# A change to a kernel

A Trainium2 kernel in raw Bass. Each change is traced through the code before it is run; then its result is given, and at the end why.

## The inputs

From the reference program:

~~~python
D_MODEL = 1024
BATCH = 1
SEQ = 256
DEPTH = 1
GRID_W = 64
CTX_LEN = 256
D_MIX = D_MODEL
HEAD_DIM = 64
RW_W = D_MIX // 4
RW_H = RW_W // HEAD_DIM
RW_DH = HEAD_DIM
RW_LW = 64
RW_LA = 64
RW_LG = 128
NA_W = D_MIX // 2
NA_H = NA_W // HEAD_DIM
NA_KR = 8
NA_KC = 16
SC_W = D_MIX - RW_W - NA_W
SC_K = 3
PEER_H = 8
PEER_NKEYS = 128
PEER_N = PEER_NKEYS * PEER_NKEYS
PEER_DQ = 256
PEER_TOPK = 16
PEER_CHUNK = 128
NORM_EPS = 1e-6
GN_EPS = 64e-5
NEG_INF = -1e30
IN_SPLITS = (RW_W, RW_W, RW_W, 2 * RW_LW, 2 * RW_LA, RW_LG, NA_W, NA_W, NA_W, SC_W, SC_W, SC_W)
D_IN = sum(IN_SPLITS)
DEPTH_2 = 4
N_MIXERS = 3
Q_BLK = 128
EPS = 1e-6
NEG = -1e30
FORCE = 1e4
NSA_HEADS = 16
NSA_DK = 64
NSA_KV = 4
NSA_REP = NSA_HEADS // NSA_KV
CMP_LEN = 32
CMP_STRIDE = 16
CMP_HID = 256
SEL_LEN = 64
SEL_TOPK = 16
WIN = 512
NSA_QW = NSA_HEADS * NSA_DK
NSA_KVW = NSA_KV * NSA_DK
NSA_IN = NSA_QW + 6 * NSA_KVW + 3 * NSA_HEADS
SB_HEADS = 16
SB_DH = D_MODEL // SB_HEADS
DIFF_HEADS = 8
D_FF = 2816
def setup_inputs(seed=0):
    out = dict(first_inputs(seed))
    for name, value in second_inputs(seed + 1).items():
        if name != "x":
            out[name + "_2"] = value
    return out
def setup_inputs(seed=0):
    import zlib
    import numpy as np
    out = dict(_drawn_inputs(seed))
    spreads = {}
    factors = {'norm1_g': 5.956,
     'norm2_g': 62.832,
     'rw_w_up': 61.401,
     'rw_a0': 64.0,
     'rw_k_k': 200.0,
     'rw_k_a': 64.0,
     'rw_lnx_g': 200.0,
     'na_rpb': 64.0,
     'diff_subln_g_2': 46.849,
     'rw_w0': 7.281,
     'rw_a_up': 3.614}
    for name, (base, spread) in spreads.items():
        noise = np.random.default_rng([zlib.crc32(name.encode()), seed]).standard_normal(out[name].shape)
        drawn = base * np.exp(spread * noise) if base else spread * noise
        out[name] = jnp.asarray(drawn.astype(out[name].dtype))
    for name, factor in factors.items():
        out[name] = (out[name] * factor).astype(out[name].dtype)
    return out
~~~

## The kernel

This version passes the check below. Parts that the changes do not touch are left out, as marked.

~~~python
from contextlib import ExitStack, contextmanager
import numpy as np
import concourse.bass as bass
from concourse import mybir
F32 = mybir.dt.float32
F32R = mybir.dt.float32r
U32 = mybir.dt.uint32
ALU = mybir.AluOpType
ACT = mybir.ActivationFunctionType
AX = mybir.AxisListType
P = 128
D = 1024
KD = D // P
T = 256
# ... lines 15 to 26 left out
NEG = -1e30
# ... lines 28 to 50 left out
        self.sem = sem
        self.base = 0
    def at(self, n):
        return self.base + n
# ... lines 55 to 58 left out
        self.sem = sem
# ... lines 60 to 78 left out
class Core:
# ... lines 80 to 143 left out
    def split_hi(self, act, n, turn=0):
        self.w_wait(act, n, turn)
        act.wait_ge(self.w_used, turn * W_SLOTS + (n - S_SLOTS + 1))
        act.activation(self.w_halves(n)[0], self.w_item(n), ACT.Copy).then_inc(self.hi_made, 1)
# ... lines 148 to 164 left out
    def split_to(self, take, ahead=S_AHEAD):
        to = min(self.w_taken + take + ahead, self.w_stream.shape[0])
        return range(self.split_issued, max(to, self.split_issued))
# ... lines 168 to 199 left out
def put(eng, is_act, out, in_, scale=1.0):
    if is_act:
        return eng.activation(out, in_, ACT.Copy, scale=scale)
    return eng.tensor_scalar(out, in_, scale, None, ALU.mult)
def in_three(pe, out, stationary, moving, start, stop):
    pe.matmul(out, stationary[0], moving[0], start=start, stop=False)
    pe.matmul(out, stationary[0], moving[1], start=False, stop=False)
    return pe.matmul(out, stationary[1], moving[0], start=False, stop=stop)
# ... lines 208 to 212 left out
        last = dve.scalar_tensor_tensor(out=core.gain[:, s, :], in0=cols[:, s, 1, :], scalar=1.0,
                                        in1=core.norm_pre[:, layer, s, :], op0=ALU.add, op1=ALU.mult)
# ... lines 215 to 218 left out
class Tail:
    def __init__(self, core, ctx, post, pre, order, room=None):
        self.core, self.post, self.pre, self.order = core, post, pre, order
# ... lines 222 to 238 left out
        core = self.core
# ... lines 240 to 251 left out
        core = self.core
# ... lines 253 to 260 left out
        core = self.core
        per = 2 if self.pre is None else 3
# ... lines 263 to 273 left out
        core = self.core
        act.preload_act_table_set("sqrt_and_others")
        seen = [0] * TT
        for i, (t, half) in enumerate(self.order if self.n_post else ()):
# ... lines 278 to 295 left out
        core = self.core
# ... lines 297 to 304 left out
        core = self.core
# ... lines 306 to 310 left out
        core = self.core
# ... lines 312 to 314 left out
        for i, (t, half) in enumerate(self.order if self.n_post else ()):
# ... lines 316 to 330 left out
        core = self.core
# ... lines 332 to 335 left out
        for half in range(2):
# ... lines 337 to 340 left out
        core = self.core
# ... lines 342 to 347 left out
        core = self.core
        per = 2 if self.pre is None else 3
# ... lines 350 to 363 left out
        core, done = self.core, self.core.dve_steps.done
# ... lines 365 to 371 left out
        core = self.core
        row = core.ones_r[:, 0:1]
# ... lines 374 to 376 left out
    def tensor(self, pe, warm=WARM):
        core = self.core
# ... lines 379 to 385 left out
        for t in range(TT):
            for k in range(KD):
                if k % 4 == 0:
                    pe.wait_ge(self.xn_made.sem, self.xn_made.at(2 * t + k // 4 + 1))
                last = pe.transpose(core.y[:, k // 2, (k % 2) * T + t * P:(k % 2) * T + (t + 1) * P],
                                    self.xn[:, t, k * P:(k + 1) * P], core.ident[:])
# ... lines 392 to 438 left out
    core.split_issued = splits.stop
# ... lines 440 to 442 left out
def ffn_stage(core, mod_part, post, pre):
# ... lines 444 to 465 left out
    with ExitStack() as ctx:
# ... lines 467 to 481 left out
        def _(sp):
# ... lines 483 to 491 left out
            for m in range(core.w_issued, w_to):
                core.load_w(sp, m)
                pair, off = divmod(m - first - 8, 3)
# ... lines 495 to 497 left out
                elif off == 0 and 0 <= pair < (n_mod - A_SLOTS) // 2:
                    for n in range(a0 + A_SLOTS + 2 * pair, a0 + A_SLOTS + 2 * pair + 2):
# ... lines 500 to 515 left out
        def _(pe):
# ... lines 517 to 568 left out
            if n_mod:
                pe.wait_ge(gated.sem, gated.at(1))
                pe.transpose(core.ps[0:n_gates, 2, 0:P], gate_cols, core.ident[:]).then_inc(turned.sem, 1)
# ... lines 572 to 576 left out
        def _(act):
# ... lines 578 to 602 left out
            if n_mod:
                act.wait_ge(turned.sem, turned.at(1))
                act.activation(gate_rows[:], core.ps[0:n_gates, 2, 0:P], ACT.Copy).then_inc(kept.sem, 1)
# ... lines 606 to 657 left out
    core.split_issued = splits.stop
def projections(core, items, units, side=None, split=True, ahead=S_AHEAD, tables=(), led=0, consts=(), beside=None):
# ... lines 660 to 733 left out
    core.split_issued = splits.stop if split else core.split_issued
# ... lines 735 to 737 left out
def across(core, src, item, out, scale=1.0):
    def half(m):
        return (P, lambda w, h, k: w[:, k, m * P:(m + 1) * P], lambda w, h, k: h[:, k, :])
    return (item, [half(0), half(1)], src,
            lambda eng, is_act, bank: put(eng, is_act, out, bank.rearrange("p (m n) -> p m n", m=2), scale))
def along(core, src, item, out, cols=WN):
    def half(t):
        return (P, lambda w, h, k: h[:, k, t * P:(t + 1) * P], lambda w, h, k: w[:, k, :])
    return (item, [half(0), half(1)], src,
            lambda eng, is_act, bank: put(eng, is_act, out,
                                          bank.rearrange("p (t n) -> p t n", t=TT)[:, :, 0:cols]))
def across_twice(core, src, item, out):
    item, halves, _, _ = across(core, src, item, None)
    def copies(eng, is_act, bank):
        pairs = bank.rearrange("p (m n) -> p m n", m=2)
# ... lines 753 to 762 left out
def out_projection(core, src, ahead=S_AHEAD, post=None, pre=None, room=None):
# ... lines 764 to 769 left out
    with ExitStack() as ctx:
# ... lines 771 to 796 left out
        def _(act):
            for k in range(0, KD, 2):
                act.activation(hi[:, k:k + 2, :], src[:, k:k + 2, :], ACT.Copy).then_inc(hi_made.sem, 1)
# ... lines 800 to 818 left out
    lo_made.passed(KD // 2)
    if tail:
        tail.passed()
    core.split_issued = splits.stop
LOGITS = 2 * BANK
L_BUFS = 3
HALVES = (slice(0, DH), slice(DH, 2 * DH))
SCORES_AHEAD = 2
def attention(core, ctx, mixer, split=True):
    nc = core.nc
    scored, logits = core.semaphore_of("at_scored"), core.semaphore_of("at_logits")
    raised, weighed = core.semaphore_of("at_raised"), core.semaphore_of("at_weighed")
    turned, copied = core.semaphore_of("at_turned"), core.semaphore_of("at_copied")
    valued, out = core.semaphore_of("at_valued"), core.semaphore_of("at_out")
    primed = core.semaphore_of("at_primed")
    tables = core.semaphore_of("tables_in")
    splits = core.split_to(0) if split else range(0)
    n_pairs, ways = mixer.pairs, mixer.value_ways
    with ExitStack() as inner:
        L = core.sb(inner, "logits", [P, L_BUFS, mixer.width])
        pT = core.sb(inner, "probs_T", [P, 2, mixer.turned_width])
        mx = core.sb(inner, "maxima", [P, L_BUFS, 6])
        sums = core.sb(inner, "sums", [P, L_BUFS, 6])
        block = inner.enter_context(nc.Block())
        @block.sync
        def _(sp):
            core.issue_w(sp, 0)
        @block.tensor
        def _(pe):
            def score(p):
                if p >= mixer.score_bufs:
                    pe.wait_ge(logits.sem, logits.at(p - mixer.score_bufs + 1))
                for last in mixer.score(pe, p):
                    last.then_inc(scored.sem, 1)
            def turn(p):
                if mixer.weighs:
                    pe.wait_ge(weighed.sem, weighed.at(p + 1))
                else:
                    pe.wait_ge(raised.sem, raised.at(p + 1))
                if p >= mixer.turn_bufs:
                    pe.wait_ge(copied.sem, copied.at(p - mixer.turn_bufs + 1))
                if mixer.turns_in_out and p >= 2:
                    pe.wait_ge(out.sem, out.at(p - 1))
# ... lines 862 to 869 stand in the diff
                score(p)
            for p in range(n_pairs):
                if p + SCORES_AHEAD < n_pairs:
                    score(p + SCORES_AHEAD)
                if p >= 1:
                    value(p - 1)
                turn(p)
            value(n_pairs - 1)
        @block.gpsimd
        def _(pool):
            for n in splits:
                core.split_lo(pool, n)
            mixer.beside(pool)
        @block.scalar
        def _(act):
            for n in splits:
                core.split_hi(act, n)
            if not mixer.primes:
                act.preload_act_table_set("exp_and_others")
            mixer.prepare_act(act)
            def prime(p):
                act.wait_ge(scored.sem, scored.at(2 * (p + 1)))
                if p >= 2:
                    act.wait_ge(logits.sem, logits.at(p - 1))
                mixer.prime(act, p).then_inc(primed.sem, 1)
            def exps(p):
                act.wait_ge(logits.sem, logits.at(p + 1))
                b = p % L_BUFS
                mixer.exps(act, p, L[:, b, :], mx[:, b, :], sums[:, b, :]).then_inc(raised.sem, 1)
            def copy(p):
                act.wait_ge(turned.sem, turned.at(p + 1))
                if p >= 2:
                    act.wait_ge(valued.sem, valued.at(ways * (p - 1)))
                mixer.copies(act, p, pT[:, p % 2, :]).then_inc(copied.sem, 1)
            def copy_out(p):
                act.wait_ge(valued.sem, valued.at(ways * (p + 1)))
                mixer.out(act, p).then_inc(out.sem, 1)
            if mixer.primes:
                act.preload_act_table_set("natural_log_exp_and_others")
                prime(0)
            for p in range(n_pairs + 2):
                if mixer.primes and p + 1 < n_pairs:
                    prime(p + 1)
                if p < n_pairs:
# ... lines 914 to 920 stand in the diff
            def logit(p):
                dve.wait_ge(scored.sem, scored.at(2 * (p + 1)))
                if p >= L_BUFS:
                    dve.wait_ge(turned.sem, turned.at(p - L_BUFS + 1))
                if mixer.primes:
                    dve.wait_ge(primed.sem, primed.at(p + 1))
                b = p % L_BUFS
                mixer.logits(dve, p, L[:, b, :], mx[:, b, :]).then_inc(logits.sem, 1)
            def weigh(p):
                dve.wait_ge(raised.sem, raised.at(p + 1))
                b = p % L_BUFS
                mixer.weigh(dve, p, L[:, b, :], sums[:, b, :]).then_inc(weighed.sem, 1)
# ... lines 933 to 944 stand in the diff
    for s in (logits, raised, turned, copied, out):
        s.passed(n_pairs)
    if mixer.weighs:
        weighed.passed(n_pairs)
    if mixer.primes:
        primed.passed(n_pairs)
    tables.passed(16 * mixer.tables)
def causal(t):
    return (t + 1) * P
def alibi(core, h, t):
    return core.alibi[:, h, T - causal(t):T]
class Pairs:
# ... lines 957 to 966 stand in the diff
        return pair, t, slice(t * P, (t + 1) * P), causal(t)
    def bank(self, p, half):
        return self.core.ps[:, 2 * (p % self.score_bufs) + half, :]
    def out_bank(self, p):
        return self.core.ps[:, 6 + p % 2, 0:P]
    def prepare(self, dve, L):
        pass
    def prepare_act(self, act):
        pass
    def beside(self, pool):
        pass
    def finish_maxima(self, dve, mx, last):
        self.core.dve_steps.done(dve, last)
        return dve.tensor_scalar(mx, mx, -1.0, None, ALU.mult)
class NSA(Pairs):
    tables = 1
    turns_in_out = True
    score_bufs = 1
    turn_bufs = 1
    pairs = NSA_HEADS // 2 * TT
    cmp_at = 4 * T
    width = 4 * T + DH
    turned_width = 2 * BANK + P
    def __init__(self, core, ctx):
        self.core = core
        self.qT = core.sb(ctx, "qT", [P, KD, T])
        self.ksT = core.sb(ctx, "ksT", [P, NSA_KV, T])
        self.kwT = core.sb(ctx, "kwT", [P, NSA_KV, T])
        self.vs = core.sb(ctx, "vs", [P, TT, NSA_KV * DH])
        self.vw = core.sb(ctx, "vw", [P, TT, NSA_KV * DH])
        self.gate = core.sb(ctx, "gate", [P, TT, 3 * NSA_HEADS])
        self.kcmpT = core.sb(ctx, "kcmpT", [P, NSA_KV, N_CMP])
        self.vcmp = core.sb(ctx, "vcmp", [DH, NSA_KV, 2 * DH])
        self.oT = core.sb(ctx, "oT", [P, KD, T])
    def prepare(self, dve, L):
        self.core.dve_steps.done(dve, dve.memset(L[:, :, self.cmp_at:], 0.0))
        tables = self.core.semaphore_of("attention_tables")
        dve.wait_ge(tables.sem, tables.at(32))
    def cmp(self, L, half):
        return L[:, self.cmp_at + half * CMP_ROWS:self.cmp_at + half * CMP_ROWS + N_CMP]
    def score(self, pe, p):
        pair, t, tok, n = self.at(p)
        g = pair // 2
        for i, keys in enumerate((self.ksT, self.kwT)):
            for half, part in enumerate(HALVES):
                pe.matmul(self.bank(p, half)[:, i * T:i * T + n], self.qT[part, pair, tok], keys[part, g, 0:n],
                          start=True, stop=True)
        return [pe.matmul(self.core.ps[:, 2 + half, 0:N_CMP], self.qT[part, pair, tok], self.kcmpT[part, g, :],
                          start=True, stop=True) for half, part in enumerate(HALVES)]
    def logits(self, dve, p, L, mx):
        core = self.core
        pair, t, _, n = self.at(p)
        for half in range(2):
            h = 2 * pair + half
            for i in range(2):
                c = (2 * half + i) * T
                dve.tensor_tensor_reduce(L[:, c:c + n], self.bank(p, half)[:, i * T:i * T + n], alibi(core, h, t),
# ... lines 1024 to 1029 left out
        for half in range(2):
# ... lines 1031 to 1036 left out
    def weigh(self, dve, p, L, sums):
        core = self.core
        pair, t, _, n = self.at(p)
        core.dve_steps.done(dve, dve.reciprocal(sums, sums))
        core.dve_steps.done(dve, dve.tensor_tensor(sums, sums, self.gate[:, t, 6 * pair:6 * pair + 6], ALU.mult))
# ... lines 1042 to 1044 left out
        for half in range(2):
# ... lines 1046 to 1049 left out
    def turn(self, pe, p, L):
        core = self.core
        _, t, _, _ = self.at(p)
        for half in range(2):
            for i in range(2):
                for j in range(t + 1):
                    c = (2 * half + i) * T + j * P
                    to = (i * (t + 1) + j) * P
                    pe.transpose(core.ps[:, 4 + half, to:to + P], L[:, c:c + P], core.ident[:])
        rows = CMP_ROWS + N_CMP
        return pe.transpose(core.ps[0:rows, 6 + p % 2, P:2 * P], L[:, self.cmp_at:self.cmp_at + rows], core.ident[:])
    def copies(self, act, p, pT):
        core = self.core
        _, t, _, _ = self.at(p)
        m = 2 * (t + 1) * P
        act.activation(pT[:, 0:2 * BANK].rearrange("p (a n) -> p a n", a=2)[:, :, 0:m], core.ps[:, 4:6, 0:m], ACT.Copy)
        rows = CMP_ROWS + N_CMP
        return act.activation(pT[0:rows, 2 * BANK:], core.ps[0:rows, 6 + p % 2, P:2 * P], ACT.Copy)
    def value(self, pe, p, pT):
        pair, t, _, _ = self.at(p)
        g = pair // 2
        O = self.out_bank(p)
        rows = CMP_ROWS + N_CMP
        pe.matmul(O, self.vcmp[0:rows, g, :], pT[0:rows, 2 * BANK:], start=True, stop=False)
        lasts = [None, None]
        for i, v in enumerate((self.vs, self.vw)):
            for j in range(t + 1):
                for half, part in enumerate(HALVES):
                    at = half * BANK + (i * (t + 1) + j) * P
                    lasts[half] = pe.matmul(O[part], v[:, j, g * DH:(g + 1) * DH], pT[:, at:at + P], start=False,
                                            stop=(i == 1 and j == t))
        return lasts
    def out(self, act, p):
        pair, _, tok, _ = self.at(p)
        return act.activation(self.oT[:, pair, tok], self.out_bank(p), ACT.Copy)
class Diff(Pairs):
# ... lines 1086 to 1091 left out
        self.core = core
# ... lines 1093 to 1105 left out
    def at(self, p):
        t, h = divmod(p, DIFF_HEADS)
        return h, t, slice(t * P, (t + 1) * P), causal(t)
# ... lines 1109 to 1124 left out
    def score(self, pe, p):
        h, _, tok, n = self.at(p)
        return [pe.matmul(self.bank(p, half)[:, 0:n], self.qT[part, h, tok], self.kT[part, h, 0:n],
                          start=True, stop=True) for half, part in enumerate(HALVES)]
    def logits(self, dve, p, L, mx):
        core = self.core
        h, t, _, n = self.at(p)
        for half in range(2):
            last = dve.tensor_tensor_reduce(L[:, half * T:half * T + n], self.bank(p, half)[:, 0:n],
                                            alibi(core, 2 * h + 1, t), 1.0, -3e38, ALU.add, ALU.max,
                                            mx[:, half:half + 1])
        return self.finish_maxima(dve, mx[:, 0:2], last)
    def exps(self, act, p, L, mx, sums):
        _, _, _, n = self.at(p)
        for half in range(2):
            part = L[:, half * T:half * T + n]
            last = act.activation(part, part, ACT.Exp, bias=mx[:, half:half + 1], accum_out=sums[:, half:half + 1])
        return last
    def weigh(self, dve, p, L, sums):
        core = self.core
        _, _, _, n = self.at(p)
        if p == 0:
            self.finish_lam(dve)
        core.dve_steps.done(dve, dve.reciprocal(sums[:, 0:2], sums[:, 0:2]))
        core.dve_steps.done(dve, dve.tensor_tensor(sums[:, 1:2], sums[:, 1:2], self.lam[:], ALU.mult))
        core.dve_steps.done(dve, dve.tensor_scalar(L[:, T:T + n], L[:, T:T + n], sums[:, 1:2], None, ALU.mult))
        return dve.scalar_tensor_tensor(out=L[:, 0:n], in0=L[:, 0:n], scalar=sums[:, 0:1], in1=L[:, T:T + n],
                                        op0=ALU.mult, op1=ALU.subtract)
    def turn(self, pe, p, L):
        core = self.core
        _, t, _, _ = self.at(p)
        for j in range(t + 1):
            last = pe.transpose(core.ps[:, 4 + p % 2, j * P:(j + 1) * P], L[:, j * P:(j + 1) * P], core.ident[:])
        return last
    def copies(self, act, p, pT):
        _, _, _, n = self.at(p)
        return act.activation(pT[:, 0:n], self.core.ps[:, 4 + p % 2, 0:n], ACT.Copy)
    def value(self, pe, p, pT):
        h, t, _, _ = self.at(p)
        for j in range(t + 1):
            last = pe.matmul(self.out_bank(p), pT[:, j * P:(j + 1) * P], self.v[:, j, h * P:(h + 1) * P],
                             start=(j == 0), stop=(j == t))
        return [last]
    def out(self, act, p):
        h, t, _, _ = self.at(p)
        act.activation(self.sq[:, t, h * P:(h + 1) * P], self.out_bank(p), ACT.Square, accum_out=self.ss[:, t, h:h + 1])
        return act.activation(self.o[:, t, h * P:(h + 1) * P], self.out_bank(p), ACT.Copy)
class Stick(Pairs):
# ... lines 1173 to 1178 stand in the diff
    turned_width = 2 * T
    def __init__(self, core, ctx):
        self.core = core
        self.qT = core.sb(ctx, "qT", [P, KD, T])
        self.kT = core.sb(ctx, "kT", [P, KD, T])
        self.v = core.sb(ctx, "v", [P, TT, D])
        self.oT = core.sb(ctx, "oT", [P, KD, T])
# ... lines 1186 to 1193 stand in the diff
        if p == 0:
            loaded = self.core.semaphore_of("tables_in")
            pe.wait_ge(loaded.sem, loaded.at(16 * self.tables))
        for half, part in enumerate(HALVES):
            pe.matmul(self.bank(p, half)[:, 0:n], self.qT[part, pair, tok], self.kT[part, pair, 0:n],
                      start=True, stop=False)
        return [pe.matmul(self.bank(p, half)[:, tok], self.core.ident[:], self.after[:], start=False, stop=True)
                for half in range(2)]
    def prime(self, act, p):
        _, _, _, n = self.at(p)
        soft = self.soft[:, p % 2, :, 0:n]
        steps = self.core.act_steps
        steps.done(act, act.activation(soft, self.scores_of(p, n), ACT.Abs))
        steps.done(act, act.activation(soft, soft, ACT.Exp, scale=-1.0))
        return act.activation(soft, soft, ACT.Ln, bias=1.0)
    def logits(self, dve, p, L, mx):
        core = self.core
        _, _, _, n = self.at(p)
        soft, scan = self.soft[:, p % 2, :, 0:n], self.scan[:, :, 0:n]
        L = L.rearrange("p (a n) -> p a n", a=2)
        S = self.scores_of(p, n)
        steps = core.dve_steps
        steps.done(dve, dve.scalar_tensor_tensor(out=soft, in0=S, scalar=0.0, in1=soft, op0=ALU.max, op1=ALU.add))
        for half in range(2):
            last = dve.tensor_tensor_scan(backwards(scan[:, half, :]), backwards(soft[:, half, :]),
                                          backwards(soft[:, half, :]), 0.0, ALU.add, ALU.bypass)
        steps.done(dve, last)
        return dve.tensor_tensor(L[:, :, 0:n], S, scan, ALU.subtract)
    def exps(self, act, p, L, mx, sums):
        _, _, _, n = self.at(p)
        both = L.rearrange("p (a n) -> p a n", a=2)[:, :, 0:n]
        return act.activation(both, both, ACT.Exp)
    def turn(self, pe, p, L):
        core = self.core
        _, t, _, _ = self.at(p)
# ... lines 1229 to 1240 stand in the diff
        lasts = [None, None]
        for j in range(t + 1):
            for half, part in enumerate(HALVES):
                h = 2 * pair + half
                at = (half * (t + 1) + j) * P
# ... lines 1246 to 1254 stand in the diff
    hT = core.h_split
    with ExitStack() as ctx:
        n = NSA(core, ctx)
        core.alibi = core.sb(ctx, "alibi", [P, NSA_HEADS, T])
        with ExitStack() as early:
            srcT = [core.sb(early, f"cmp_src{i}", [P, NSA_KV, T]) for i in range(2)]
            units = [across(core, hT, i, n.qT[:, 2 * i:2 * i + 2, :], DH ** -0.5) for i in range(4)]
            for i in range(2):
                units += [across_twice(core, hT, 4 + i, srcT[i][:])]
            for i, dst in enumerate((n.ksT, n.kwT)):
                units += [across_twice(core, hT, 6 + i, dst[:])]
            units += [along(core, hT, 8, n.vs[:]), along(core, hT, 9, n.vw[:]),
                      along(core, hT, 10, n.gate[:], 3 * NSA_HEADS)]
            pe_col = core.sb(early, "cmp_pe", [P, 2, CMP_LEN // 2])
            w2 = core.sb(early, "cmp_w2", [P, 2, 2, DH])
            consts = core.semaphore_of("cmp_consts")
            blk = core.sb(early, "cmp_blk", [P, 2, CMP_LEN // 2, NSA_KV * N_CMP])
            def blocks(dve, u, copied):
                if u not in BLOCKS_BEHIND:
                    return
                piece = BLOCKS_BEHIND.index(u)
                if piece == 0:
                    for by in range(2):
                        dve.wait_ge(copied[by].sem, copied[by].at(KEY_UNIT // 2 + 1))
                    dve.wait_ge(consts.sem, consts.at(32))
                build_blocks(dve, blk, srcT, pe_col, 0, range(*BLOCK_PIECES[piece:piece + 2]))
            projections(core, NSA_PROJ, units, ahead=0, tables=[(core.alibi[:], "alibi")], led=LEAD,
                        consts=[(pe_col[:], core.io["cmp_pe"][j], consts), (w2[:], core.io["cmp_w2"][j], consts)],
                        beside=blocks)
            core.next_whole(4)
            compress(core, n, blk, w2, srcT, pe_col)
        attention(core, ctx, n)
        out_projection(core, n.oT, 1, 1, 2, tail_room(core.alibi, n.ksT))
KEY_UNIT = 4
BLOCKS_BEHIND = (KEY_UNIT + 1, KEY_UNIT + 3, KEY_UNIT + 5)
BLOCK_PIECES = (0, 5, 10, CMP_LEN // 2)
def build_blocks(dve, blk, srcT, pe_col, i, taps):
    for c in taps:
        for up in range(2):
            part = slice(up * DH, (up + 1) * DH)
            t0 = 2 * c + up
            src = srcT[i][part, :, t0:t0 + (N_CMP - 1) * CMP_STRIDE + 1:CMP_STRIDE]
            dst = blk[part, i, c, :].rearrange("p (g n) -> p g n", g=NSA_KV)
            last = dve.tensor_scalar(dst, src, pe_col[part, i, c:c + 1], None, ALU.add)
    return last
def compress(core, n, blk, w2, srcT, pe_col):
# ... lines 1301 to 1307 left out
    with ExitStack() as ctx:
        hT = flat(n.oT)[:, 0:4 * nb].rearrange("p (i m n) -> p i m n", i=2, m=2)
# ... lines 1310 to 1372 left out
    core.split_issued = splits.stop
# ... lines 1374 to 1377 left out
def stick_stage(core):
    with ExitStack() as ctx:
# ... lines 1380 to 1383 left out
        projections(core, 12, units, tables=[(n.after[:], "after")], led=LEAD)
        attention(core, ctx, n)
        out_projection(core, n.oT, 1, 1, 2, [flat(n.qT), flat(n.kT), flat(n.v)])
def diff_stage(core, layer):
# ... lines 1388 to 1393 left out
    with ExitStack() as ctx:
        n = Diff(core, ctx, lam_init)
        core.alibi = core.sb(ctx, "alibi", [P, NSA_HEADS, T])
# ... lines 1397 to 1401 left out
        projections(core, 12, units, tables=[(core.alibi[:], "alibi")], led=LEAD,
                    consts=[(n.lam_in[:].rearrange("p n d -> p (n d)"), lam_dram.partition_broadcast(P), consts),
                            (g[:], core.io["subln_g"], consts)])
        attention(core, ctx, n)
        oT = n.qT
        with ExitStack() as inner:
# ... lines 1408 to 1420 left out
            def _(act):
# ... lines 1422 to 1425 left out
                for k in range(0, KD, 2):
                    act.wait_ge(turned.sem, turned.at(k // 2 + 1))
                    act.activation(oT[:, k:k + 2, :], core.ps[:, k // 2, :].rearrange("p (k n) -> p k n", k=2),
                                   ACT.Copy, scale=g[:, 0:1])
            @block.tensor
            def _(pe):
                for t in range(TT):
                    pe.wait_ge(normed.sem, normed.at(t + 1))
                    for k in range(KD):
                        last = pe.transpose(core.ps[:, k // 2, (k % 2) * T + t * P:(k % 2) * T + (t + 1) * P],
                                            sq[:, t, k * P:(k + 1) * P], core.ident[:])
                        if t == TT - 1 and k % 2:
                            last.then_inc(turned.sem, 1)
        out_projection(core, oT, 1, 1, 2, tail_room(core.alibi, n.kT))
# ... lines 1440 to 1447 left out
        core.mod_cols = core.sb(ctx, "mod_cols", [P, 6 * KD])
        core.ones_r = core.sb(ctx, "ones_r", [P, P], F32R)
        core.cmp_bias = core.sb(ctx, "cmp_bias", [P, NSA_HEADS, TT, N_CMP])
        core.cmp_valid = core.sb(ctx, "cmp_valid", [P, TT, N_CMP])
# ... lines 1452 to 1488 left out
def attention_tables():
# ... lines 1490 to 1502 left out
    after = np.where(np.arange(P)[None, :] < q, np.float32(0.0), np.float32(NEG))
    return {"alibi": alibi, "cmp_bias": cmp_bias, "cmp_valid": cmp_valid, "after": after,
            "ident": np.eye(P, dtype=np.float32)}
# ... lines 1506 to 1598 left out
def rw_tile_stage(core, rw, a, t, mods):
# ... lines 1600 to 1606 left out
    with ExitStack() as ctx:
# ... lines 1608 to 1635 left out
        tok = slice(t * P, (t + 1) * P)
# ... lines 1637 to 1648 left out
        def _(act):
# ... lines 1650 to 1662 left out
            for i in range(n_ch):
                act.wait_ge(s["turn1"].sem, s["turn1"].at(i + 1))
                act.activation(chT[:, i, :, :], core.ps[:, 4 + i, :].rearrange("p (h n) -> p h n", h=RW_H),
                               ACT.Copy).then_inc(s["turn1_out"].sem, 1)
            for d in range(2):
                act.wait_ge(w["cv"][d].sem, w["cv"][d].at(2))
                act.activation(kc[:, 1, :, d, :], half(6 + d, 0), ACT.Copy).then_inc(w["cv_out"][d].sem, 1)
            for level in range(1, LEVELS):
                for d in range(2):
                    act.wait_ge(w["lvl_z"][d].sem, w["lvl_z"][d].at(2 * level + 2))
                    act.activation(lvl(d, 2), half(4 * d, 0), ACT.Copy).then_inc(w["lvl_z_out"][d].sem, 1)
            for d in range(2):
                act.wait_ge(w["mg"][d].sem, w["mg"][d].at(2))
                act.activation(mg[:, d, :, :], core.ps[:, 4 * d + 2, :].rearrange("p (h n) -> p h n", h=RW_H),
                               ACT.Copy, scale=-1.0).then_inc(w["mg_out"][d].sem, 1)
        @block.vector
        def _(dve):
# ... lines 1680 to 1747 left out
            for d in range(2):
                dve.wait_ge(w["maps"][d].sem, w["maps"][d].at(2))
                for c in range(2):
                    n = place_of(t, c, d)
                    eye = core.ident[part(d), d * DH:(d + 1) * DH]
# ... lines 1753 to 1755 left out
                if is_x:
                    x = t - TT
                    for c in range(2):
                        bank, at = map_bank(d, c)
                        ch = slice(c * CHUNK, (c + 1) * CHUNK)
                        dve.tensor_tensor(rw.qT[part(d), x, :, ch], heads(core.ps[part(d), bank, at:at + RW_W]),
# ... lines 1762 to 1769 left out
        def _(pe):
            for i in range(2):
                for d in range(2):
                    last = pe.matmul(core.ps[:, d, i * RW_W:(i + 1) * RW_W], a.waT[part(d), i, tok],
# ... lines 1774 to 1787 left out
            for i in range(n_ch):
                for h in range(RW_H):
                    src = kc[:, 0, h, :, :] if i == 0 else bx[:, i - 1, h, :, :]
                    last = pe.transpose(core.ps[:, 4 + i, h * P:(h + 1) * P], src.rearrange("p d n -> p (d n)"),
                                        core.ident[:])
# ... lines 1793 to 1838 left out
            for d in range(2):
                pe.wait_ge(w["mg_out"][d].sem, w["mg_out"][d].at(1))
                if is_x:
                    for h in range(RW_H):
                        for c in range(2):
                            ch = slice(c * CHUNK, (c + 1) * CHUNK)
                            bank, at = map_bank(d, c)
                            pe.matmul(core.ps[part(d), bank, at + h * DH:at + (h + 1) * DH], mg[ch, d, h, 0:DH],
# ... lines 1847 to 1883 left out
def rw_chain_stage(core, rw, m):
# ... lines 1885 to 1893 left out
    with nc.Block() as block:
# ... lines 1895 to 1905 left out
        def _(act):
            act.wait_ge(chunks.sem, chunks.at(1))
            act.activation(m.turned[:, 0, :], core.y[0:in_rest, 0, 0:P], ACT.Copy).then_inc(kept_rows.sem, 1)
            act.activation(m.turned[0:in_all - in_rest, 1, :], core.y[0:in_all - in_rest, 0, P:2 * P],
                           ACT.Copy).then_inc(kept_rows.sem, 1)
        @block.tensor
        def _(pe):
            pe.transpose(core.y[0:in_rest, 0, 0:P], m.cols[:].rearrange("p v k -> p (v k)"), core.ident[:])
            pe.transpose(core.y[0:in_all - in_rest, 0, P:2 * P], core.gate_cols[:].rearrange("p v k -> p (v k)"),
                         core.ident[:]).then_inc(chunks.sem, 1)
# ... lines 1916 to 1956 left out
def rw_output_stage(core, rw, a, outT):
# ... lines 1958 to 1963 left out
    with ExitStack() as ctx:
# ... lines 1965 to 1973 left out
        def _(act):
# ... lines 1975 to 1978 left out
            act.activation(outT[:, 0:2, :], core.ps[:, 1, :].rearrange("p (k n) -> p k n", k=2), ACT.Copy)
        @block.tensor
        def _(pe):
# ... lines 1982 to 1988 left out
            for k in range(2):
                for x in range(TT):
                    last = pe.transpose(core.ps[:, 1, k * T + x * P:k * T + (x + 1) * P],
                                        rw.y[:, x, k * P:(k + 1) * P], core.ident[:])
# ... lines 1993 to 2027 left out
def opening_stage(core, m, cond_rows, hT, hcT, xn, xc, rows, loads):
# ... lines 2029 to 2031 left out
    consts, rows_in = core.semaphore_of("mod1_consts"), core.semaphore_of("cond_rows_in")
# ... lines 2033 to 2038 left out
    with ExitStack() as ctx:
# ... lines 2040 to 2043 left out
        sums = core.sb(ctx, "mod_sums", [P, 2, 2 * KD])
        block = ctx.enter_context(nc.Block())
        @block.sync
        def _(sp):
            sp.dma_start(cond[:], core.io["cond1_in"]).then_inc(cond_in.sem, 16)
            sp.dma_start(core.x[:], core.io["x_in"]).then_inc(x_in.sem, 16)
            sp.dma_start(core.ident[:], core.io["ident"]).then_inc(ident_in.sem, 16)
# ... lines 2051 to 2062 left out
        def _(act):
# ... lines 2064 to 2068 left out
            for k in range(0, KD, 2):
                act.wait_ge(turned.sem, turned.at(k // 2 + 1))
                act.activation(hT[:, k:k + 2, :], core.y[:, k // 2, :].rearrange("p (k n) -> p k n", k=2),
                               ACT.Copy).then_inc(kept.sem, 1)
            act.wait_ge(core.a_used, MOD1_FIRST)
            act.activation(rows[:, 0:2 * BANK].rearrange("p (c n) -> p c n", c=2), core.ps[0:2, 0:2, :],
                           ACT.Copy).then_inc(rows_out.sem, 1)
# ... lines 2076 to 2119 left out
        def _(pe):
            def turns(w, src):
                pe.wait_ge(scaled.sem, scaled.at(TT * (w + 1)))
                for k in range(KD):
                    if w and k % 2 == 0:
                        pe.wait_ge(kept.sem, kept.at(k // 2 + 1))
                    for t in range(TT):
                        last = pe.transpose(core.y[:, k // 2, (k % 2) * T + t * P:(k % 2) * T + (t + 1) * P],
                                            src[:, t, k * P:(k + 1) * P], core.ident[:])
# ... lines 2129 to 2144 left out
            for c in range(2 * KD):
                last = pe.transpose(core.ps[:, 0, 2 * c:2 * c + 2], rows[:, c * P:(c + 1) * P], core.ident[0:2, 0:2])
            last.then_inc(cols_in.sem, 1)
    core.retire(x_in=16, ctx_in=16, ident_in=16, cond_in=16, mod1_consts=32, cond_rows_in=48, cond_made=1,
                open_means=2, open_roots=2, open_scaled=2 * TT, open_turned=KD, open_kept=KD // 2,
                open_rows_out=2, open_cols_in=1, open_shaped=1)
# ... lines 2151 to 2164 left out
def first_projections(core, a, hT, hcT, side):
    def unit_g(item):
        return (item, [(P, lambda w, h, k: w[:, k, 0:P], lambda w, h, k: h[:, k, :])], [hT],
                lambda eng, is_act, bank: put(eng, is_act, a.gT[:], bank[:, 0:T]))
# ... lines 2169 to 2181 left out
    projections(core, PROJ1, units, side, split=False)
class Neighbours(Pairs):
    turn_bufs = 1
# ... lines 2185 to 2188 left out
        self.core, self.a, self.outT = core, a, outT
# ... lines 2190 to 2209 left out
    def score(self, pe, p):
        pair, _, tok, _ = self.at(p)
        return [pe.matmul(self.bank(p, half), self.a.qT[part, pair, tok], self.a.kT[part, pair, :],
                          start=True, stop=True) for half, part in enumerate(HALVES)]
    def logits(self, dve, p, L, mx):
        pair, t, _, _ = self.at(p)
        for half in range(2):
            S = self.bank(p, half)
            c = half * 2 * T
            dve.tensor_tensor_reduce(L[:, c:c + T], S[:, 0:T], self.bias[:, 2 * pair + half, t, :], 1.0, -3e38,
# ... lines 2220 to 2225 left out
        for half in range(2):
# ... lines 2227 to 2231 left out
        both = L.rearrange("p (a n) -> p a n", a=2)
        return dve.tensor_tensor(both, both, wide(sums[:, 0:2], 2 * T), ALU.mult)
    def turn(self, pe, p, L):
        core = self.core
        for half in range(2):
            for j in range(2 * TT):
                last = pe.transpose(core.ps[:, 4 + half, j * P:(j + 1) * P],
                                    L[:, half * 2 * T + j * P:half * 2 * T + (j + 1) * P], core.ident[:])
        return last
    def copies(self, act, p, pT):
        return act.activation(pT.rearrange("p (a n) -> p a n", a=2), self.core.ps[:, 4:6, :], ACT.Copy)
    def value(self, pe, p, pT):
        pair, _, _, _ = self.at(p)
        O = self.out_bank(p)
        lasts = [None, None]
        for j in range(2 * TT):
            for half, part in enumerate(HALVES):
                h = 2 * pair + half
                at = half * 2 * T + j * P
                lasts[half] = pe.matmul(O[part], self.a.nv[:, j, h * DH:(h + 1) * DH], pT[:, at:at + P],
                                        start=(j == 0), stop=(j == 2 * TT - 1))
        return lasts
    def out(self, act, p):
        pair, _, tok, _ = self.at(p)
        return act.activation(self.outT[:, 2 + pair, tok], self.out_bank(p), ACT.Copy)
def mask_neighbours(core, pool, bias, loaded):
    pool.wait_ge(loaded.sem, loaded.at(16))
    for half in range(P // GRID):
# ... lines 2260 to 2271 left out
        attention(core, ctx, Neighbours(core, ctx, a, outT), split=False)
# ... lines 2273 to 2292 left out
    core.retire(rw_consts=RW_CONSTS)
def mixed_stage(core, m):
# ... lines 2295 to 2297 left out
    with ExitStack() as ctx:
# ... lines 2299 to 2322 left out
        def _(act):
            act.wait_ge(mean.sem, mean.at(1))
            act.activation(ss[:], ss[:], ACT.Sqrt).then_inc(root.sem, 1)
            for k in range(0, KD, 2):
                act.wait_ge(turned.sem, turned.at(k // 2 + 1))
                act.activation(core.hT[:, k:k + 2, :], core.ps[:, k // 2, :].rearrange("p (k n) -> p k n", k=2),
                               ACT.Copy)
        @block.tensor
        def _(pe):
            pe.wait_ge(rows.sem, rows.at(TT))
            for k in range(KD):
                for t in range(TT):
                    last = pe.transpose(core.ps[:, k // 2, (k % 2) * T + t * P:(k % 2) * T + (t + 1) * P],
                                        core.h2[:, t, k * P:(k + 1) * P], core.ident[:])
# ... lines 2337 to 2364 left out
def peer_stage(core, m):
# ... lines 2366 to 2377 left out
    with ExitStack() as ctx:
# ... lines 2379 to 2483 left out
        def _(act):
            def copy_q(h):
# ... lines 2486 to 2488 left out
                act.activation(qT[:, h % 2], core.ps[:, h % 2, :].rearrange("p (m n) -> p m n", m=2),
                               ACT.Copy).then_inc(q_copied.sem, 1)
# ... lines 2491 to 2501 left out
            for b in range(BATCHES):
# ... lines 2503 to 2509 left out
                for e in range(PER_BATCH):
                    if (PER_BATCH * b + e) % DVE_EVERY:
                        act.activation(diag[:, b % G_BATCHES, e, :], core.ident[:], ACT.Copy,
# ... lines 2513 to 2661 left out
        self.row = core.sb(ctx, "cond2_row", [P, D])
# ... lines 2663 to 2666 left out
        self.core, self.m = core, m
        self.last_item = core.w_taken + RW_ITEMS
    def finish(self, dve):
        core, m, cols = self.core, self.m, self.cols
# ... lines 2671 to 2684 left out
        core.hT = core.sb(ctx, "hT", [P, KD, T])
# ... lines 2686 to 2738 left out
        core.h2 = core.sb(ctx, "h2", [P, TT, D])
        core.final_g = core.sb(ctx, "final_g", [P, D])
# ... lines 2741 to 2743 left out
def first_layout(a):
# ... lines 2745 to 2753 left out
    tok = np.arange(T)
    row, col = tok // GRID, tok % GRID
# ... lines 2756 to 2759 left out
    same = s // CHUNK == t // CHUNK
# ... lines 2761 to 2763 left out
    row = s % CHUNK
    for d in range(2):
        before = (s > t) if d else (s < t)
        cums[:, d, 0] = ((before | (s == t)) & same) * np.float32(LOG_DECAY)
        cums[:, d, 1] = (before & same) * np.float32(LOG_DECAY)
        before = (row > col) if d else (row < col)
# ... lines 2770 to 2777 left out
    tiles = lambda y: np.ascontiguousarray(y.reshape(TT, P, D).transpose(1, 0, 2))
# ... lines 2779 to 2835 left out
def build_program(nc, io, out, mod_rows):
    with ExitStack() as ctx:
        core = Core(nc, ctx)
        core.mod_rows = mod_rows
        core.gates_in = core.semaphore_of("gates_in")
        core.io = io
        core.w_stream, core.a_stream = io["w_stream"], io["a_stream"]
        core.m_stream, core.t_stream = io["m_stream"], io["t_stream"]
        core.ps = ctx.enter_context(nc.psum_tensor("ps", [P, BANKS, BANK], F32))
        core.y = core.ps[:, 4:8, :]
        core.ring = core.sb(ctx, "w_ring", [P, W_SLOTS, ITEM])
        core.x = core.sb(ctx, "x", [P, TT, D])
        core.cond = core.sb(ctx, "cond2", [P, KD])
        core.ident = core.sb(ctx, "identity", [P, P])
        core.ones = core.sb(ctx, "ones", [P, 1])
        core.eps = core.sb(ctx, "eps", [P, 1])
        core.shift = core.sb(ctx, "shift", [P, 3, KD])
        core.gain = core.sb(ctx, "gain", [P, 3, KD])
        core.gate_cols = core.sb(ctx, "gate_cols", [P, 3, KD])
        core.norm_pre = core.sb(ctx, "norm_pre", [P, DEPTH, 3, KD])
        core.norm_post = core.sb(ctx, "norm_post", [P, 3, KD])
        core.gates = core.sb(ctx, "gates", [P, 3, D])
# ... lines 2858 to 2878 left out
~~~

## The check

Each version is built for the chip and then run in the instruction-level simulator with its race detector on. The run must end, and the outputs must be finite and agree with the reference within bounds. A version can fail by a data race, a semaphore race, a deadlock, NaN or inf, wrong values, a read of memory that it has not written, or a refusal by the build. The simulator fills memory that was never written with NaN and refuses most reads of bytes that still belong to an earlier tile.

## Change 1, to the kernel above

~~~diff
--- before.py
+++ after.py
@@ -862,8 +862,8 @@
                 mixer.turn(pe, p, L[:, p % L_BUFS, :]).then_inc(turned.sem, 1)
             def value(p):
                 pe.wait_ge(copied.sem, copied.at(p + 1))
-                if p >= 2:
-                    pe.wait_ge(out.sem, out.at(p - 1))
+                if p >= mixer.out_bufs:
+                    pe.wait_ge(out.sem, out.at(p - mixer.out_bufs + 1))
                 for last in mixer.value(pe, p, pT[:, p % 2, :]):
                     last.then_inc(valued.sem, 1)
             for p in range(SCORES_AHEAD):
@@ -914,7 +914,7 @@
                     exps(p)
                 if 1 <= p <= n_pairs:
                     copy(p - 1)
-                if p >= 2:
+                if p >= 2 and not mixer.out_by_vector:
                     copy_out(p - 2)
         @block.vector
         def _(dve):
@@ -933,12 +933,20 @@
             mixer.prepare(dve, L)
             if mixer.tables and not mixer.masked_scores:
                 dve.wait_ge(tables.sem, tables.at(16 * mixer.tables))
+            def copy_out(p):
+                dve.wait_ge(valued.sem, valued.at(ways * (p + 1)))
+                mixer.out(dve, p).then_inc(out.sem, 1)
             logit(0)
             for p in range(n_pairs):
+                if mixer.out_by_vector and p >= 2:
+                    copy_out(p - 2)
                 if p + 1 < n_pairs:
                     logit(p + 1)
                 if mixer.weighs:
                     weigh(p)
+            if mixer.out_by_vector:
+                copy_out(n_pairs - 2)
+                copy_out(n_pairs - 1)
     core.split_issued = splits.stop if split else core.split_issued
     scored.passed(2 * n_pairs)
     valued.passed(ways * n_pairs)
@@ -957,10 +965,12 @@
     primes = False
     weighs = True
     masked_scores = False
+    out_by_vector = False
     tables = 0
     turns_in_out = False
     score_bufs = 2
     turn_bufs = 2
+    out_bufs = 2
     value_ways = 2
     def at(self, p):
         pair, t = p // TT, p % TT
@@ -1173,6 +1183,10 @@
     primes = True
     weighs = False
     masked_scores = True
+    out_by_vector = True
+    score_bufs = 3
+    turn_bufs = 1
+    out_bufs = 1
     tables = 1
     pairs = D // P * TT
     width = 2 * T
@@ -1186,8 +1200,12 @@
         self.soft = core.sb(ctx, "soft", [P, 2, 2, T])
         self.scan = core.sb(ctx, "scan", [P, 2, T])
         self.after = core.sb(ctx, "after", [P, P])
+    def bank(self, p, half):
+        return self.core.ps[:, 2 * (p % self.score_bufs) + half, :]
+    def out_bank(self, p):
+        return self.core.ps[:, 7, 0:P]
     def scores_of(self, p, n):
-        b = 2 * (p % 2)
+        b = 2 * (p % self.score_bufs)
         return self.core.ps[:, b:b + 2, 0:n]
     def score(self, pe, p):
         pair, _, tok, n = self.at(p)
@@ -1229,12 +1247,12 @@
         for half in range(2):
             for j in range(t + 1):
                 to = (half * (t + 1) + j) * P
-                last = pe.transpose(core.ps[:, 4 + p % 2, to:to + P], L[:, half * T + j * P:half * T + (j + 1) * P],
+                last = pe.transpose(core.ps[:, 6, to:to + P], L[:, half * T + j * P:half * T + (j + 1) * P],
                                     core.ident[:])
         return last
     def copies(self, act, p, pT):
         _, _, _, n = self.at(p)
-        return act.activation(pT[:, 0:2 * n], self.core.ps[:, 4 + p % 2, 0:2 * n], ACT.Copy)
+        return act.activation(pT[:, 0:2 * n], self.core.ps[:, 6, 0:2 * n], ACT.Copy)
     def value(self, pe, p, pT):
         pair, t, _, _ = self.at(p)
         O = self.out_bank(p)
@@ -1246,9 +1264,9 @@
                 lasts[half] = pe.matmul(O[part], self.v[:, j, h * DH:(h + 1) * DH], pT[:, at:at + P],
                                         start=(j == 0), stop=(j == t))
         return lasts
-    def out(self, act, p):
+    def out(self, dve, p):
         pair, _, tok, _ = self.at(p)
-        return act.activation(self.oT[:, pair, tok], self.out_bank(p), ACT.Copy)
+        return dve.tensor_copy(self.oT[:, pair, tok], self.out_bank(p))
 NSA_PROJ = 11
 def nsa_stage(core, j):
     nc = core.nc
~~~

### Trace

1. The diff, hunk by hunk.
 - PE `value(p)`: the wait on `at_out` becomes `p >= mixer.out_bufs`, value `out.at(p - mixer.out_bufs + 1)`.
 - ACT loop: `copy_out(p - 2)` is skipped when `mixer.out_by_vector`.
 - DVE: gains `copy_out`, called before `logit(p + 1)` from p = 2, plus two calls after the loop. It touches `at_valued`, `at_out`, the output bank and `oT`.
 - `Pairs`: `out_by_vector = False`, `out_bufs = 2`.
 - `Stick`: `out_by_vector = True`, `score_bufs = 3`, `turn_bufs = 1`, `out_bufs = 1`.
 - `Stick.bank`, `out_bank`, `scores_of`: scores in banks 0 to 5, output in bank 7.
 - `Stick.turn` and `copies`: bank 6 in place of 4 and 5.
 - `Stick.out`: `dve.tensor_copy` in place of an ACT Copy.

2. Do the other mixers keep their protocol? NSA, Diff and Neighbours all derive from `Pairs`, so `out_bufs` is 2 and the wait is again `out.at(p - 1)` from p = 2. `out_by_vector` is False, so ACT still calls `copy_out` and the DVE closure is defined and never called. Nothing changes for them; closed by the two class defaults.

3. The bank map for Stick. p % 3 gives pairs of banks (0,1), (2,3), (4,5). The transposes take bank 6 and values take bank 7. With `core.ps` as `[P, BANKS, BANK]` and `core.y = core.ps[:, 4:8, :]`, index 7 exists. At t = 1, `to` runs 0, 128, 256, 384, each plus 128, so bank 6 is filled to 512 columns, and `copies` reads 2n = 512. At t = 0 two blocks are written and 2n = 256 columns are read. No role shares a bank with another role, and `bank` and `scores_of` use the same modulus.

4. Score banks: can PE overwrite scores still being read? The wait is `logits.at(p - mixer.score_bufs + 1)`. score(3) writes banks 0 and 1 and waits for logits count 1, which is logit(0). score(7) writes banks 2 and 3 and waits for 5, which is logit(4), the previous user of that slot. The last, score(15), writes banks 0 and 1 and waits for 13, logit(12). The readers are ACT `prime` (its Abs) and DVE `logits`. `logit(p)` waits `primed.at(p + 1)`, and `primed` is on the Ln that follows the Abs through `steps.done`, so a finished logit covers both readers. The increment is on the final `dve.tensor_tensor(L..., S, scan...)`, the last reader of S. ACT and DVE reading one bank at once would also collide, by the Trainium skill's PSUM page; the `primed` wait keeps them apart.

5. Are the shared scratch buffers safe with three score slots? `soft` remains two deep by p % 2. `prime(p)` waits `logits.at(p - 1)` from p = 2, so logit(p - 2) is complete before slot p % 2 is rewritten. `L` stays three deep: `logit(p)` waits `turned.at(p - 2)`, turn(p - 3) complete, and exps on that slot precedes that turn through `raised`. These indices do not depend on `score_bufs`.

6. Bank 6, now single. turn(p) writes after `copied.at(p)`, since `turn_bufs` is 1, so copy(p - 1) is complete: turn(1) waits 1, turn(8) waits 8, turn(15) waits 15. ACT `copy(p)` waits `turned.at(p + 1)`. `pT` has two slots: copy(2) waits `valued.at(2)`, value(0) complete, and copy(15) waits `valued.at(28)`, value(13) complete. That wait is in `copy` itself, so it does not depend on the removed ACT `copy_out`. Closed by the `copied` wait.

7. Bank 7, also single. value(0) has no out wait. value(1) waits `out.at(1)`, value(8) waits `out.at(8)`, value(15) waits `out.at(15)`; each is the completed copy_out of the pair before. DVE `copy_out(p)` waits `valued.at(2 * (p + 1))`. `value` returns one final matmul for each half, two increments a pair, matching `ways` = 2. Could the count mix pairs, value(p + 1) adding early? It cannot begin before `out.at(p + 1)`, which is that same copy_out. The engine-attached increment is the completion signal the Trainium skill's PSUM page asks for. The halves write partitions 0 to 63 and 64 to 127, so each `start=(j == 0)` clears bits only in its own quadrants.

8. Does the tighter ring deadlock? Take the first trips.
 - PE: score 0, 1, 2, turn(0), score(3), value(0), turn(1), score(4), value(1).
 - ACT: prime 0, prime 1, exps 0, prime 2, exps 1, copy 0, prime 3, exps 2, copy 1.
 - DVE: logit 0, 1, 2, copy_out 0, logit 3, copy_out 1, logit 4.
 prime(2) needs logit(0) and score(2), both available. exps(1) needs logit(1), earlier on DVE. copy(0) needs turn(0), which needs exps(0). score(3) needs logit(0). So value(0) completes without logit(3), copy_out(0) proceeds, and then value(1) has `out` = 1.

9. Middle trip, DVE p = 8: copy_out(6) needs value(6), in PE trip 7 behind score(9), which needs logit(6). value(6) needs out 6, copy_out(5), done in DVE trip 7. It also needs copy(6), in ACT trip 7 behind prime(8) and exps(7). prime(8) needs score(8) and logit(6); exps(7) needs logit(7), done in DVE trip 6. copy(6) needs turn(6), in PE trip 6 behind value(5), which needs copy_out(4), done in DVE trip 6. Every arrow points to earlier work.

10. The end, n_pairs = 8 * 2 = 16. DVE trip 15 does copy_out(13) and no logit. Then copy_out(14) needs value(14), in PE trip 15; its `out` 14 came from copy_out(13). copy(14) comes in ACT trip 15 after exps(15), whose logit(15) ran in DVE trip 14. turn(15) follows with copied 15. ACT trip 16 does copy(15), and value(15) needs `out` 15 from copy_out(14). Finally copy_out(15) needs valued 32. The cycle question closes: all sixteen copies occur once, p - 2 covering 0 to 13 and the tail 14 and 15.

11. Semaphore bookkeeping. `out` receives 16 increments, all from DVE in this block, and `out.passed(n_pairs)` matches; `valued.passed(ways * n_pairs)` is 32. `valued` was waited on by ACT for both copies; now ACT waits in `copy` and DVE in `copy_out`, with PE the only incrementer. In earlier attention blocks ACT raised `at_out`, but each block has its own `nc.Block()` and all counts there are waited or finished before the next. The Block's exit code is not printed; the last `oT` writer moves from ACT to DVE with the same kind of unwaited last increment.

12. Is the new operand legal and ordered? VectorE may read PSUM and write SBUF, with one PSUM input here. `oT` is `[P, KD, T]`, and the slice `[:, pair, tok]` is 128 by 128, matching `[:, 7, 0:P]`. Its DVE neighbours, the last op of a logit and the first op of the next, share no bytes with it. This one-input copy, whose input is in PSUM, is no cross-quadrant hazard.

13. Weighing. The riskiest new access is value(p) overwriting the single bank 7, and `pe.wait_ge(out.sem, out.at(p - mixer.out_bufs + 1))` closes it. The DVE wait for value(p - 2) does not depend on a later logit, so no cycle forms. The values copied are unchanged. The forecast is a pass, with the Block exit and left-out lines the small remaining risk.

Verdict before the run: it passes the check (chance of passing: 94 in 100).

### Result

The version passed the check. It also gave the right result on a Trainium2 chip.

## Why change 1 passed

A near version failed with a data race:

~~~text
PsumBankConflict: PSUM bank conflict (core 0): PE WRITE(ps) and the earlier PE WRITE(ps) both use PSUM bank 0, partitions 0-31, and nothing orders them: the earlier instruction is PE instruction #8766 and engine PE is only synchronized with PE instructions through #8765. PSUM collision: two Tensor Engine matmuls from different row tiles (stationary operands at SBUF partitions 0 and 64, tiling mode 64x128) write the same PSUM bank quadrant (partitions 0-127 and 0-127) without ordering. The PE array runs different row tiles of one tiling mode concurrently; on trn2 this is NRT error 1004 (PSUM_COLLISION) at 4 or more fp32 columns per matmul and silently wrong sums at 1-2 columns.
[cut]
~~~

From that version to this one (the hunks that bear on the fault; 4 others are left out):

~~~diff
--- before.py
+++ after.py
@@ -1184,5 +1185,7 @@
     masked_scores = True
     out_by_vector = True
-    score_bufs = 4
+    score_bufs = 3
+    turn_bufs = 1
+    out_bufs = 1
     tables = 1
     pairs = D // P * TT
@@ -1199,7 +1202,10 @@
         self.after = core.sb(ctx, "after", [P, P])
     def bank(self, p, half):
-        return self.core.ps[:, p % self.score_bufs, half * T:(half + 1) * T]
+        return self.core.ps[:, 2 * (p % self.score_bufs) + half, :]
+    def out_bank(self, p):
+        return self.core.ps[:, 7, 0:P]
     def scores_of(self, p, n):
-        return self.core.ps[:, p % self.score_bufs, :].rearrange("p (a n) -> p a n", a=2)[:, :, 0:n]
+        b = 2 * (p % self.score_bufs)
+        return self.core.ps[:, b:b + 2, 0:n]
     def score(self, pe, p):
         pair, _, tok, n = self.at(p)
@@ -1209,7 +1215,7 @@
         for half, part in enumerate(HALVES):
             pe.matmul(self.bank(p, half)[:, 0:n], self.qT[part, pair, tok], self.kT[part, pair, 0:n],
-                      start=(half == 0), stop=False)
-        return [pe.matmul(self.bank(p, half)[:, tok], self.core.ident[:], self.after[:], start=False,
-                          stop=(half == 1)) for half in range(2)]
+                      start=True, stop=False)
+        return [pe.matmul(self.bank(p, half)[:, tok], self.core.ident[:], self.after[:], start=False, stop=True)
+                for half in range(2)]
     def prime(self, act, p):
         _, _, _, n = self.at(p)
~~~

The easiest place to break is `Stick.score`. Half 0 multiplies `self.qT[part, pair, tok]` from partitions 0 to 63, half 1 from 64 to 127, so the two matmuls are different row tiles and both write all 128 output partitions.

The deciding rule is in the message and in the Trainium skill's PSUM page: different row tiles may not write one bank quadrant at once, and software must order them. PE queue order is not enough.

Here `return self.core.ps[:, 2 * (p % self.score_bufs) + half, :]` gives half 0 an even bank and half 1 an odd one, on every `p`, so the halves never meet.

The near version used `self.core.ps[:, p % self.score_bufs, half * T:(half + 1) * T]`, both halves in one bank at disjoint columns. Its message names bank 0 and stationary operands at partitions 0 and 64, mode 64x128. The pair is likely the two half matmuls of one `score` call with `p % 4` equal to 0. The flag `start=(half == 0)` handles bits, not this collision.

Three double-bank score slots take banks 0 to 5, so transposes are left bank 6 and values bank 7, each single. The `copied` and `out` waits cover those.

The trace in hindsight. The forecast was right. Steps 6, 7 and 8 to 10 closed the single banks and the new wait ring; their counts agree with the code, including `copied` 15, `valued` 28 and 32, and `out` 15. But the sharpest risk went unasked: step 3 separates banks by role, and step 4 protects a slot in time, without testing the two 64-row halves of one score against each other. The facts in step 3, pairs (0,1), (2,3), (4,5), do keep them apart. Step 11 leaned on the unprinted Block exit; the pass settles that doubt for the simulator, and the right result on the chip is a run of its own.

To carry over. When a change repacks PSUM banks, check each pair of matmuls of one tiling mode whose stationary operands start at different partitions, here 0 and 64: their outputs need different banks or quadrants, or a wait or an explicit drain between the two, and disjoint columns of one bank do not separate them.
